# A change to a kernel

A Trainium2 kernel in raw Bass. Each change is traced through the code before it is run; then its result is given, and at the end why.

## The inputs

From the reference program:

~~~python
D_MODEL = 1024
BATCH = 1
SEQ = 1024
DEPTH = 2
CHUNK = 64
CONV_W = 4
EPS = 1e-6
F32 = jnp.float32
GDN_HEADS = 4
GDN_DK = 128
GDN_DV = 128
GDN_W = GDN_HEADS * GDN_DV
SSD_HEADS = 16
SSD_P = 64
SSD_N = 128
SSD_GROUPS = 2
SSD_W = SSD_HEADS * SSD_P
RET_HEADS = 4
RET_DK = 128
RET_DV = 128
RET_W = RET_HEADS * RET_DV
ROPE_BASE = 10000.0
MIX_W = GDN_W + SSD_W + RET_W
GDN_SIZES = [GDN_HEADS * GDN_DK, GDN_HEADS * GDN_DK, GDN_W, GDN_W, GDN_HEADS, GDN_HEADS]
SSD_SIZES = [SSD_W, SSD_GROUPS * SSD_N, SSD_GROUPS * SSD_N, SSD_W, SSD_HEADS]
RET_SIZES = [RET_HEADS * RET_DK, RET_HEADS * RET_DK, RET_W, RET_W]
IN_SIZES = GDN_SIZES + SSD_SIZES + RET_SIZES
N_IN = sum(IN_SIZES)
GDN_CONV_CH = 2 * GDN_HEADS * GDN_DK + GDN_W
SSD_CONV_CH = SSD_W + 2 * SSD_GROUPS * SSD_N
kernel_name = "hybrid_gdn_ssd_retention_parallel_groups"
_drawn_inputs = setup_inputs
def setup_inputs(seed: int = 0) -> dict:
    key = jax.random.key(seed)
    ks = jax.random.split(key, 16)
    nrm = jax.random.normal
    def inv_softplus_dt(k, shape):
        dt = jnp.exp(jax.random.uniform(k, shape, F32, np.log(1e-3), np.log(1e-1)))
        return dt + jnp.log(-jnp.expm1(-dt))
    return {
        "x": nrm(ks[0], (BATCH, SEQ, D_MODEL), F32),
        "pre_norm": 1.0 + 0.05 * nrm(ks[1], (DEPTH, D_MODEL), F32),
        "post_norm": 1.0 + 0.05 * nrm(ks[2], (DEPTH, D_MODEL), F32),
        "w_in": nrm(ks[3], (DEPTH, D_MODEL, N_IN), F32) * D_MODEL ** -0.5,
        "gdn_conv": nrm(ks[4], (DEPTH, CONV_W, GDN_CONV_CH), F32) * CONV_W ** -0.5,
        "gdn_A_log": jnp.log(jax.random.uniform(ks[5], (DEPTH, GDN_HEADS), F32, 1.0, 16.0)),
        "gdn_dt_bias": inv_softplus_dt(ks[6], (DEPTH, GDN_HEADS)),
        "gdn_norm": 1.0 + 0.05 * nrm(ks[7], (DEPTH, GDN_DV), F32),
        "ssd_conv": nrm(ks[8], (DEPTH, CONV_W, SSD_CONV_CH), F32) * CONV_W ** -0.5,
        "ssd_conv_b": 0.02 * nrm(ks[9], (DEPTH, SSD_CONV_CH), F32),
        "ssd_A_log": jnp.log(jax.random.uniform(ks[10], (DEPTH, SSD_HEADS), F32, 1.0, 16.0)),
        "ssd_dt_bias": inv_softplus_dt(ks[11], (DEPTH, SSD_HEADS)),
        "ssd_D": 1.0 + 0.1 * nrm(ks[12], (DEPTH, SSD_HEADS), F32),
        "ssd_norm": 1.0 + 0.05 * nrm(ks[13], (DEPTH, SSD_W), F32),
        "ret_norm": 1.0 + 0.05 * nrm(ks[14], (DEPTH, RET_DV), F32),
        "w_out": nrm(ks[15], (DEPTH, MIX_W, D_MODEL), F32) * MIX_W ** -0.5,
    }
def setup_inputs(seed=0):
    import zlib
    import numpy as np
    out = dict(_drawn_inputs(seed))
    spreads = {}
    factors = {'gdn_norm': 2.947, 'ret_norm': 3.054, 'ssd_conv_b': 3.076}
    for name, (base, spread) in spreads.items():
        noise = np.random.default_rng([zlib.crc32(name.encode()), seed]).standard_normal(out[name].shape)
        drawn = base * np.exp(spread * noise) if base else spread * noise
        out[name] = __import__('jax').numpy.asarray(drawn.astype(out[name].dtype))
    for name, factor in factors.items():
        out[name] = (out[name] * factor).astype(out[name].dtype)
    return out
~~~

## The kernel

This version passes the check below. Parts that the changes do not touch are left out, as marked.

~~~python
from contextlib import ExitStack
import numpy as np
import concourse.bass as bass
from concourse import mybir
ALU = mybir.AluOpType
ACT = mybir.ActivationFunctionType
F32 = mybir.dt.float32
F32R = mybir.dt.float32r
P = 128
D, SEQ, DEPTH = 1024, 1024, 2
HALF = 512
NT = HALF // P
KD = D // P
PARTS = DEPTH * SEQ // HALF
EPS = 1e-6
GH, SH, RH = 4, 16, 4
SG, SP = 2, 64
HG = SH // SG
DK = 128
NDEC = GH + SH
NSM = GH + NDEC
LEVELS = 7
TAPS = 4
GROUPS = 4
PC = 256
N_GDN_PC, N_GZ, N_BC, N_SZ, N_SX, N_RET = 6, 2, 2, 2, 2, 8
PIECES = ([("gz", 0)] + [("gdn", i) for i in range(4)] + [("gz", 1)] + [("gdn", i) for i in range(4, N_GDN_PC)]
# ... lines 28 to 30 left out
AT = {piece: i for i, piece in enumerate(PIECES)}
W_RING = 2
Q = KD
SBUF = 224 * 1024 - 1
UNITS = D // PC
SLOTS = 2
MIX_BANKS = (2, 3, 4, 5, 6)
LAM = [1.0 - 2.0 ** (-5.0 - h) for h in range(RH)]
C_ID, C_UP, C_LOW, C_ONE, C_PW = 0, 128, 256, 384, 512
C_PW2 = C_PW + 8
C_ZERO = C_PW2 + 8
C_LEV = C_ZERO + 4
C_DM = C_LEV + LEVELS * 128
C_QD = C_DM + RH * 128
C_KD = C_QD + RH * 128
C_END = C_KD + RH
ROPE = NT * (DK // 2 + DK)
Q_CONV, Q_BIAS, Q_PRE, Q_MIX = 0, 96, 108, 116
Q_END = Q_MIX + 16
R_A, R_DT, R_D, R_END = 0, NDEC, 2 * NDEC, 2 * NDEC + SH
def constants():
    c = np.zeros((P, C_END), np.float32)
    r = np.arange(P)
    c[:, C_ID:C_ID + P] = np.eye(P)
    c[:, C_UP:C_UP + P] = r[:, None] <= r[None, :]
    c[:, C_LOW:C_LOW + P] = r[:, None] > r[None, :]
    c[:, C_ONE:C_ONE + P] = 1.0
    for k in range(LEVELS):
        b = 1 << k
        same = (r[:, None] // (2 * b)) == (r[None, :] // (2 * b))
        upper = same & (r[:, None] // b % 2 == 0) & (r[None, :] // b % 2 == 1)
# ... lines 62 to 70 left out
    half = DK // 2
# ... lines 72 to 108 left out
def front_steps():
    out = []
    def add(step, *needs):
        out.append((step, needs))
# ... lines 113 to 120 left out
    for p in range(PARTS):
        for i, piece in enumerate(PIECES):
            for half in range(2):
# ... lines 124 to 148 left out
                        add(("small_turn", p))
                    if (i, half, q) == (2, 0, 3):
                        add(("small2", p))
                if (i, half) == (0, 1):
                    add(("small", p))
    return out
def make_plan():
    mix = [s for p in range(PARTS) for s in mixing_steps(p)]
    front = front_steps()
    plan, at, outs, tail = [], {}, [], []
    clock = {"pe": 0, "act": 0, "dve": 0, "pool": 0, "port": 0, "dma": 0, "table": None}
    def run(engine, work, *after, shared=False):
        begin = max([clock[engine], clock["port"] if shared else 0] + [at.get(e, 0) for e in after])
        clock[engine] = begin + work
        if shared:
            clock["port"] = begin + work - 100
        return clock[engine] + 60
    def act(work, *after, table=None):
        if table and table != clock["table"]:
            clock["table"] = table
            work += TABLE
        return run("act", work, *after)
    def dma(work, *after):
        return run("dma", work, *after) + 1700
    def load_piece(n, after=()):
        for half in range(2):
            at["w_in", n, half] = dma(MB if n // len(PIECES) % 2 else MB // 2, *after)
    def needs(step):
# ... lines 177 to 196 left out
        if k == "split_out":
            return [("raw", out_no(step))]
        if k in ("gdn_decay", "gdn_turn"):
            return [("small2", p) if k == "gdn_decay" else ("silu", 24 * p + 3 * r[0] + 2)]
        if k == "gdn_x0":
            return [("xt", p, r[0])]
        if k == "gdn_p":
# ... lines 204 to 222 left out
        if k == "x_turn":
            return [("silu", 24 * p + 19 + 4 * r[0])]
        if k == "ssd_l":
            return [("xt_ssd", p, *r)]
        if k == "ssd_exp":
            return [("ssd_diff", p, *r)]
        if k == "ssd_mask":
# ... lines 230 to 253 left out
    def play(step):
        k, p = step[:2]
        r = step[2:]
        after = needs(step)
        pe = lambda w: run("pe", w, *after, "banks")
        dve = lambda w, *e: run("dve", w, *e)
        both = lambda w, *e: run("dve", w, *e, shared=True)
        pool = lambda w, *e: run("pool", w, *e, shared=True)
        def mark(name, time):
            at[name] = time
        def put(name, time, engine, work):
            at["_"] = time
            at[name] = run(engine, work, "_")
# ... lines 267 to 286 left out
            mark("n", act(470, "n", table="exp"))
            mark(("small_turn", p), dve(4200, "n"))
        elif k == "small2":
            mark("n", pe(600))
            mark(("small2", p), act(620, "n", table="exp"))
        elif k == "proj":
            i, half, q = r
            n = len(PIECES) * p + i
            end = pe(SLICE)
# ... lines 296 to 331 left out
                    at["unit", u + 1] = dma(MB // 2, "n")
            mark(("acc", p, r[2]) if r[0] == GROUPS - 1 and r[1] == UNITS - 1 else "n", dve(640, "n"))
        elif k == "gdn_decay":
            mark("n", pe(4 * TURN))
            mark("n", dve(640, "n"))
            mark("n", both(640, "n"))
            mark("n", act(600, "n", table="exp"))
            mark(("et", p, r[0]), pool(1290, "n"))
        elif k == "gdn_turn":
            mark("n", pe(12 * TURN))
            mark("n", act(1100, "n"))
# ... lines 343 to 379 left out
            mark("n", pe(LINE) + 100)
            mark(("gdn_oo", p, r[0]), pe(LINE) + 100)
            mark(("state", p, *r), dve(300, "n"))
        elif k == "gdn_fin1":
            mark("n", dve(650, *after))
            both(650, "n")
            mark(("gdn_squares", p, r[0]), act(600, "n"))
        elif k in ("gdn_fin2", "ret_fin2"):
# ... lines 388 to 403 left out
                mark("n", pe(4 * TURN) + 100)
                mark(("xt_ssd", p, r[0], c), act(500, "n"))
        elif k == "ssd_l":
            mark("n", pe(8 * TURN))
            mark("x", both(600))
            pool(1050, "x")
            mark("n", dve(1250, "n"))
            mark(("ssd_diff", p, *r), both(700, "n"))
        elif k == "ssd_exp":
            mark(("ssd_exp", p, *r), act(1060, *after, table="exp"))
        elif k == "ssd_mask":
            mark(("ssd_lg", p, *r), both(1200, *after))
        elif k == "ssd_y":
            g, c = r
            mark("z", pe(4 * LINE))
            mark("y", pe(8 * LINE))
            mark("w", pe(4 * LINE))
            dve(640, "z")
            both(700)
            mark("x", pool(1050))
# ... lines 424 to 467 left out
    done, smalls = {("small", -1)}, -1
# ... lines 469 to 472 left out
    def bank_due(step):
        tags = [tag for pool, tag in bank_uses(step) if pool == "mix"]
        times = []
        for j, tag in enumerate(tags):
            n = len(held) + j - len(MIX_BANKS)
            if 0 <= n < len(held):
                times.append(at.get(("emptied", held[n]), FAR) - 440 * j)
        return max(times, default=0)
    def emit(step):
        plan.append(step)
        at["banks"] = bank_due(step)
        play(step)
        done.add(step)
        for pool, tag in bank_uses(step):
            if pool == "mix":
                held.append(tag)
                if (step[0], tag[-1]) != ("gdn_turn", "v"):
                    at["emptied", tag] = clock["act" if emptied_by_act(step, tag) else "dve"] + 60
        if step[0] == "gdn_x0":
            at["emptied", ("gdn_turn", *step[1:], "v")] = clock["dve"] + 60
        if step[0] == "split_small":
            nonlocal smalls
            smalls = step[1]
        for chain, s in side_steps(step):
            sides[chain].append(s)
        if step[0] == "out" and step[4] == NT // 2 - 1:
            p, u = divmod(out_no(step) + 1, GROUPS * UNITS)
            if p % 2 == 0 and p < PARTS:
                sides["unit"].append(("split_out", p, *divmod(u, UNITS)))
        if step[0] == "mix_turn":
            outs.extend(("out", *step[1:3], u, tp) for u in range(UNITS) for tp in range(NT // 2))
    def known(step):
        k, p = step[:2]
        r = step[2:]
        need = {"gdn_turn": lambda: half_after(p, AT["gdn", (3 * r[0] + 2) // 2], (3 * r[0] + 2) % 2),
                "gdn_decay": lambda: ("small2", p),
                "split_out": lambda: ("small2", p) if r == (0, 0) else None,
                "gdn_p": lambda: ("gdn_fin1", p, r[0] - 1) if r[1] == 1 and r[0] else None,
                "gdn_fin1": lambda: ("proj", p, AT["gz", r[0] // 2], 1, Q - 1),
# ... lines 512 to 525 left out
        return need is None or need in done
    def due(step):
        return max([at.get(e, 0) for e in needs(step)] + [bank_due(step)])
    mix_at = front_at = apart = 0
    while mix_at < len(mix) or front_at < len(front) or outs or turns or any(sides.values()):
# ... lines 531 to 540 left out
        step = mix[mix_at] if mix_at < len(mix) and known(mix[mix_at]) else None
# ... lines 542 to 546 left out
        wait = due(step) - now if step else OUT_WAIT + 1
        late = not front_needs and due(front[front_at][0]) > now + LATE
        stuck = any(n and n[0] not in ("split", "rescale") for n in front_needs) or front_at == len(front)
        unit = outs[0] if outs and ("small", smalls) in done and (outs[0][1] % 2 or ("split_out", *outs[0][1:4]) in done) else None
        if unit and due(unit) <= now + NEAR and (late or stuck or wait > OUT_WAIT and apart >= APART):
            emit(outs.pop(0))
            apart = 0
# ... lines 554 to 557 left out
        elif front_needs and front_needs[0] and front_needs[0][0] in ("split", "rescale"):
# ... lines 559 to 565 left out
    return plan
def emptied_by_act(step, tag):
    k = step[0]
    return (k in ("small", "small2", "gdn_x0", "x_turn") or k == "gdn_p" and tag != step
            or (k, tag[-1]) in (("gdn_turn", "q"), ("gdn_s", "q"), ("bc_turn", 0), ("ret_turn", "k")))
def half_after(p, i, half):
    return ("proj", p, i + half, 1 - half, Q - 1)
OUT_WAIT = 2500
LATE = 1000
SPLIT_FROM = 7
APART = 10
NEAR = 300
FAR = 1e12
SLICE, LINE, TURN, UNIT, TABLE, MB = 705, 224, 109, 24 * 119, 1283, 3200
TAIL = (PARTS * GROUPS - 1) * UNITS
def out_no(step):
    return (step[1] * GROUPS + step[2]) * UNITS + step[3]
def unit_split_no(u):
    return u - GROUPS * UNITS * ((u // (GROUPS * UNITS) + 1) // 2)
def split_no(n):
    return n - len(PIECES) * ((n // len(PIECES) + 1) // 2)
def loads_done(n):
    return sum(32 if m // len(PIECES) % 2 else 16 for m in range(n % W_RING, n + 1, W_RING))
def kept_done(n):
    return sum(32 for m in range(n % W_RING, n + 1, W_RING) if m // len(PIECES) % 2 == 0)
def slot_of(p, i, half):
    kind = PIECES[i][0]
    if kind == "gdn":
        return 10 * p + (2 * PIECES[i][1] + half) // 3
    if kind == "sx":
        return 10 * p + 4 + PIECES[i][1]
    if kind == "ret":
        return 10 * p + 6 + PIECES[i][1] // 2
    return None
def slot_reader(n):
    p, j = divmod(n, 10)
    if j < 4:
        return ("gdn_gram", p, j)
    if j < 6:
        return ("x_turn", p, j - 4)
    return ("ret_o", p, j - 6, NT - 1)
def gate_of(p, i):
    kind = PIECES[i][0]
    return {"gz": 4 * p, "sz": 4 * p + 1 + (PIECES[i][1] if kind == "sz" else 0), "ret": 4 * p + 3}.get(kind)
def frees(p, i, half):
    need = []
    n = slot_of(p, i, half)
    if n is not None and n >= SLOTS:
        need.append(slot_reader(n - SLOTS))
    g = gate_of(p, i)
    if g is not None and g >= 2:
        need.append(("mix_turn", (g - 2) // 4, (g - 2) % 4))
    if PIECES[i][0] == "bc" and p:
        need.append(("ssd_y", p - 1, SG - 1, NT - 1))
    return need
def no_state(step):
    return step[1] % 2 == 0 and step[3] == 0
def bank_uses(step):
    k = step[0]
    if k == "norm":
        return [("mix", (*step, j)) for j in range(2)]
    if k in ("small", "small_turn", "small2", "gdn_decay", "gdn_x0", "gdn_xx", "gdn_v"):
        return [("mix", step)]
    if k == "gdn_p":
        return [("mix", step)] + [("mix", (*step, "t"))] * (step[3] > 1)
# ... lines 631 to 645 left out
        return [("mix", (*step, j)) for j in range(2)]
    if k == "x_turn":
        return [("mix", (*step, c)) for c in range(NT)]
    if k == "ssd_l":
        return [("mix", (*step, j)) for j in range(2)]
    if k == "ssd_y":
        return [("mix", (*step, j)) for j in "zyw"]
    if k == "ret_turn":
# ... lines 654 to 659 left out
def hybrid_kernel(nc, x, w_in, w_small, w_out, cons, rope, pars, rows, post_norm, out):
# ... lines 661 to 668 left out
            counts[pool] += 1
    x1 = nc.dram_tensor("x_mid", (SEQ, D), F32, kind="Internal").ap()
    wo_split = nc.dram_tensor("wo_split", (GROUPS * UNITS, 2, P, 4 * PC), F32, kind="Internal").ap()
    w_split = nc.dram_tensor("w_split", (len(PIECES), 2, P, KD * PC), F32, kind="Internal").ap()
    with ExitStack() as ctx:
        def sb(name, *shape, dtype=F32):
            return ctx.enter_context(nc.sbuf_tensor(name, [P, *shape], dtype))
        def sem(name):
            return ctx.enter_context(nc.semaphore(name))
        ps = ctx.enter_context(nc.psum_tensor("ps", [P, 8, 512], F32))
        at = -(-(SBUF - nc.sbuf_bytes_remaining) // 32) * 32
# ... lines 680 to 685 left out
        con = sb("con", C_END)
# ... lines 687 to 705 left out
        dt = sb("dt", NT, NDEC)
        dg = sb("dg", NT, NDEC)
        dec = sb("dec", 3, NT, NDEC)
        cum = sb("cum", NT, NDEC)
        ss = sb("ss", 16)
        fss = sb("fss", NT)
        rs = sb("rs", 16)
# ... lines 713 to 717 left out
        et = sb("et", GH, NT, P)
# ... lines 719 to 723 left out
        flat = wk[:, :, :, :].rearrange("p a c n -> p (a c n)")
# ... lines 725 to 728 left out
        LGs = (flat[:, 4096:5120], flat[:, 5120:6144])
# ... lines 730 to 736 left out
        smT = flat[0:NSM, 2560:3072]
        small = flat[:, 3072:3072 + NT * NSM].rearrange("p (t n) -> p t n", t=NT)
        rot = raw[:, 0, 0:512]
        filled = [sem(f"filled{b}") for b in range(8)]
        emptied = [sem(f"emptied{b}") for b in range(8)]
        loaded = sem("consts_loaded")
        w_in_sem = [[sem(f"piece_loaded{i}_{j}") for j in range(2)] for i in range(W_RING)]
# ... lines 744 to 749 left out
        last_in = [sem(f"x_last_loaded{i}") for i in range(NT)]
        pars_in, later = sem("pars_loaded"), sem("later_consts_loaded")
        xf_in = sem("xf_loaded")
        x_stored = [sem(f"x_stored{t}") for t in range(NT)]
        rope_in, post_in = sem("rope_loaded"), sem("post_loaded")
        act_step, dve_step, pool_step = sem("act_step"), sem("dve_step"), sem("pool_step")
        names = ["nega_ready", "x_squares", "x_rstd", "x_normed", "sm_abs", "sm_exp", "sm_beta_exp", "sm_decays",
                 "conv_begun", "conv_done", "silu_done", "gdn_k_squares", "gdn_sums", "gdn_rstd", "gdn_diff", "gdn_exp", "gdn_et", "gdn_xt", "gdn_kq", "o_gated",
                 "gdn_used", "o_squares", "o_mean", "o_rstd", "o_mixed", "ssd_diff", "ssd_exp", "ssd_lg", "ssd_xdt", "ssd_xw", "ssd_xd",
                 "ssd_state", "ssd_ygated", "ssd_squares", "ssd_chunk_squares", "ssd_mean", "ssd_rstd", "ssd_mixed", "ret_rot", "ret_sum", "ret_kd",
                 "gdn_state", "ret_state", "f_squares", "f_rstd", "f_done",
                 "states_clear", "w_hi_ready", "w_lo_ready", "wsm_hi_ready", "wsm_lo_ready",
                 "wo_hi_ready", "wo_lo_ready", "mix_hi"]
        S = {n: sem(n) for n in names}
        ident = con[:, C_ID:C_ID + P]
        upper = con[:, C_UP:C_UP + P]
        lower = con[:, C_LOW:C_LOW + P]
        ones = con[:, C_ONE:C_ONE + P]
        pw = con[:, C_PW:C_PW + 8]
        pw2 = con[:, C_PW2:C_PW2 + 8]
        def bank(tag):
            return ps[:, bank_of[tag], :]
        def bank4(tag, n=NT):
            return bank(tag).rearrange("p (c n) -> p c n", c=n)
        def wait_filled(eng, tag):
            eng.wait_ge(filled[bank_of[tag]], use_of[tag] + 1)
        def wait_emptied(eng, tag):
            eng.wait_ge(emptied[bank_of[tag]], use_of[tag] + 1)
        def empty(ins, tag):
            ins.then_inc(emptied[bank_of[tag]], 1)
        def over_rows(a, n=NT):
            return a.unsqueeze(1).broadcast_to([P, n, a.shape[1]])
        def over_cols(a, m=P):
            return a.unsqueeze(2).broadcast_to([P, a.shape[1], m])
# ... lines 784 to 797 left out
        where = {s: i for i, s in enumerate(plan)}
        units, loads = [], []
# ... lines 800 to 832 left out
        for p in range(PARTS):
            loads.append((where["mix_turn", p, 2], p, ("post", p)))
            loads.append((where["gdn_decay", p, 0], p, ("rope", p)))
        loads.append((-3, PARTS, ("later", 0)))
        loads.sort()
        block = ctx.enter_context(nc.Block())
        def ssd_before(s):
            m = NT * (SG * s[1] + s[2]) + s[3] - 1
            return ("ssd_y", m // (NT * SG), m // NT % SG, m % NT)
        def slot_wait(eng, n):
            if n is None or n < SLOTS:
                return
            r = slot_reader(n - SLOTS)
            if r[0] == "gdn_gram":
                wait_filled(eng, (*r, 1))
                eng.wait_ge(S["gdn_kq"], GH * r[1] + r[2] + 1)
            elif r[0] == "x_turn":
                wait_filled(eng, (*r, NT - 1))
            else:
                wait_filled(eng, r)
        def gate_wait(eng, G):
            if G >= 2:
                wait_filled(eng, ("mix_turn", (G - 2) // 4, (G - 2) % 4, NT - 1))
        def x_rows(p, t):
            r = (p % 2) * HALF + t * P
            return (x if p < 2 else x1)[r:r + P, :]
        def tail_parts(u):
            at = (slice(None), u // 2, slice(u % 2 * 4 * PC, (u % 2 + 1) * 4 * PC))
            return w_hi[at], w_lo[at]
        def kept_units(n):
            return sum(units[m][0] == "out" and units[m][1] % 2 == 0 for m in range(n % 2, n + 1, 2))
        @block.sync
        def _(sp):
            for _, n, key in loads:
# ... lines 867 to 893 left out
                    if p:
                        sp.wait_ge(S["ret_sum"], 2 * RH * p)
                    sp.dma_start(rp[:], rope[p % 2]).then_inc(rope_in, 16)
                elif kind == "store":
                    t = key[2]
                    sp.wait_ge(S["f_done"], NT * p + t + 1)
                    r = (p % 2) * HALF + t * P
# ... lines 901 to 949 left out
        def loaded_unit(eng, u):
            n = unit_no[u]
            eng.wait_ge(wo_in[n % 2], 16 * (n // 2 + 1))
        def wsm_parts(p):
            r, n = unit_no["small", p] % 2, KD * NSM
            return wo[:, r, 0:n], wo_parts[:, r, 0:n], wo_parts[:, r, n:2 * n]
        @block.tensor
        def _(pe):
            last_use = {}
            def opened(tag):
                if use_of[tag]:
                    pe.wait_ge(emptied[bank_of[tag]], use_of[tag])
                return bank(tag)
            def close(ins, tag):
                ins.then_inc(filled[bank_of[tag]], 1)
            def mm(o, a, b, start=True, stop=True):
                return nc.tensor.matmul(o, a, b, start=start, stop=stop)
            def turn(o, a):
                return nc.tensor.transpose(o, a, ident)
            pe.wait_ge(loaded, 16)
            for s in plan:
# ... lines 971 to 995 left out
                elif k == "small2":
                    pe.wait_ge(S["sm_decays"], p + 1)
                    b = opened(s)
                    n = NT * NDEC
                    for j, m in enumerate((upper, lower, ones)):
                        i = mm(b[:, j * n:(j + 1) * n], m, dg[:].rearrange("p t n -> p (t n)"))
                    close(i, s)
                elif k == "proj":
# ... lines 1004 to 1055 left out
                            mm(o, m_hi, lo[:, kk, :], False, False)
                            i = mm(o, m_lo, hi[:, kk, :], False, kk == 3)
                    close(i, s)
                elif k == "gdn_decay":
                    h = s[2]
                    wait_emptied(pe, ("small2", p))
                    b = opened(s)
                    for c in range(NT):
                        i = turn(b[:, c * P:(c + 1) * P], cum[:, c, h:h + 1].broadcast_to([P, P]))
                    close(i, s)
                elif k == "gdn_turn":
                    h = s[2]
                    n = 10 * p + h
                    pe.wait_ge(S["silu_done"], 24 * p + 3 * h + 3)
                    for name in "kqv":
                        j = "qkv".index(name)
# ... lines 1072 to 1147 left out
                elif k == "mix_turn":
                    G = 4 * p + s[2]
# ... lines 1150 to 1172 left out
                elif k == "x_turn":
# ... lines 1174 to 1176 left out
                    for c in range(NT):
                        tag = (*s, c)
                        b = opened(tag)
                        for j in range(4):
                            i = turn(b[:, j * P:(j + 1) * P], slot[:, n % SLOTS, j * HALF + c * P:j * HALF + (c + 1) * P])
                        close(i, tag)
                elif k == "ssd_l":
                    g, c = s[2:]
                    for j in range(2):
                        tag = (*s, j)
                        b = opened(tag)
                        for hh in range(4):
                            h = GH + HG * g + 4 * j + hh
                            i = turn(b[:, hh * P:(hh + 1) * P], cum[:, c, h:h + 1].broadcast_to([P, P]))
                        close(i, tag)
                elif k == "ssd_y":
                    g, c = s[2:]
# ... lines 1194 to 1204 left out
                    LG = LGs[m % 2]
# ... lines 1206 to 1254 left out
        def _(dve):
            n_step = [0]
            def chain(ins):
                n_step[0] += 1
                ins.then_inc(dve_step, 1)
                dve.wait_ge(dve_step, n_step[0])
            tt, ts, stt = nc.vector.tensor_tensor, nc.vector.tensor_scalar, nc.vector.scalar_tensor_tensor
            def clear_states():
                nc.vector.memset(st_s[:].rearrange("p a b -> p (a b)"), 0.0).then_inc(S["states_clear"], 1)
            def mean_eps(src, dst, width, name):
                ts(dst, src, 1.0 / width, EPS, ALU.mult, ALU.add).then_inc(S[name], 1)
            def masked_gram(m, c):
                dve.wait_ge(S["ssd_exp"], m + 1)
                L3 = LGs[m % 2].rearrange("p (h n) -> p h n", h=HG)
                tt(L3, L3, over_rows(gT[:, c, :], HG), ALU.mult).then_inc(S["ssd_lg"], 1)
# ... lines 1270 to 1274 left out
            for s in plan:
# ... lines 1276 to 1363 left out
                        dve.sem_inc(S["ret_rot"], 1)
                elif k == "gdn_decay":
                    h = s[2]
                    wait_filled(dve, s)
                    empty(tt(et[:, h], bank4(s), over_cols(cum[:, :, h]), ALU.subtract), s)
                    wait_emptied(dve, s)
                    ts(et[:, h], et[:, h], 0.0, None, ALU.min).then_inc(S["gdn_diff"], 1)
                elif k == "gdn_turn":
                    h = s[2]
                    n = GH * p + h
# ... lines 1374 to 1386 left out
                    chain(nc.vector.tensor_reduce(gss[:, 4:8], junk[:, 0, :].rearrange("p (c n) -> p c n", c=NT),
                                                  mybir.AxisListType.X, ALU.add))
                    ts(gss[:, 4:8], gss[:, 4:8], EPS, None, ALU.add).then_inc(S["gdn_sums"], 1)
                    tag = (*s, "k")
                    empty(tt(kdc, bank4(tag), over_cols(dec[:, 1, :, h]), ALU.mult), tag)
                elif k == "gdn_gram":
                    h = s[2]
                    n = GH * p + h
                    own = sc[:, n % 2]
                    if n == 0:
                        dve.wait_ge(later, 16 * DEPTH)
                    dve.wait_ge(S["gdn_et"], n + 1)
                    tag = (*s, 0)
                    wait_filled(dve, tag)
                    for c in range(NT):
# ... lines 1402 to 1533 left out
                elif k == "ssd_y":
                    g, c = s[2:]
                    m = NT * (SG * p + g) + c
                    G = 4 * p + 1 + g
# ... lines 1538 to 1565 left out
                elif k == "ssd_l":
# ... lines 1567 to 1573 left out
                        dve.wait_ge(S["ssd_xw"], m - 1)
                        wait_filled(dve, (*ssd_before(ssd_before(s)), "y"))
                    tt(v8(xdt[m % 2]), v8(xt[:, c, :]), per_head(dt[:, c, heads]), ALU.mult).then_inc(S["ssd_xdt"], 1)
                    for j in range(2):
                        tag = (*s, j)
                        wait_filled(dve, tag)
                        own = slice(GH + HG * g + 4 * j, GH + HG * g + 4 * j + 4)
                        empty(tt(LGs[m % 2][:, j * 512:(j + 1) * 512].rearrange("p (h n) -> p h n", h=4), bank4(tag),
                                 over_cols(cum[:, c, own]), ALU.subtract), tag)
                    wait_emptied(dve, tag)
                    ts(LGs[m % 2], LGs[m % 2], 0.0, None, ALU.min).then_inc(S["ssd_diff"], 1)
                elif k == "ssd_mask":
                    g, c = s[2:]
# ... lines 1587 to 1620 left out
        def _(act):
            A = nc.scalar.activation
            n_step = [0]
            def chain(ins):
                n_step[0] += 1
                ins.then_inc(act_step, 1)
                act.wait_ge(act_step, n_step[0])
            silu_at = None
            junk_read = []
            def square_into_junk(read_by):
                if junk_read:
                    act.wait_ge(*junk_read.pop())
                junk_read.append(read_by)
# ... lines 1634 to 1637 left out
            for s in plan:
# ... lines 1639 to 1645 left out
                    A(junk[:].rearrange("p a b -> p (a b)"), x_tile(n), ACT.Square, accum_out=xss[:, 2 * (n % 2):2 * (n % 2) + 1]).then_inc(S["x_squares"], 1)
# ... lines 1647 to 1649 left out
                    A(x_tile(n), x_tile(n), ACT.Copy, scale=xrs[:, n % 2:n % 2 + 1]).then_inc(S["x_normed"], 1)
# ... lines 1651 to 1690 left out
                elif k == "split_small":
                    loaded_unit(act, ("small", p))
                    w, _, hi = wsm_parts(p)
                    A(hi, w, ACT.Copy).then_inc(S["wsm_hi_ready"], 1)
                elif k == "small2":
                    wait_filled(act, s)
                    A(cum[:].rearrange("p t n -> p (t n)"), bank(s)[:, 0:NT * NDEC], ACT.Copy)
                    empty(A(dec[:].rearrange("p j t n -> p (j t n)"), bank(s)[:, 0:3 * NT * NDEC], ACT.Exp), s)
                elif k == "proj" and s[4] == Q - 1:
                    i, half = s[2], s[3]
                    tag = s[:4]
# ... lines 1702 to 1726 left out
                    elif kind in ("gz", "sz"):
                        j = PIECES[i][-1]
                        G = gate_of(p, i)
# ... lines 1730 to 1732 left out
                    elif PIECES[i][1] % 2:
                        h = PIECES[i][1] // 2
                        G = gate_of(p, i)
# ... lines 1736 to 1799 left out
                elif k == "ssd_exp":
                    g, c = s[2:]
                    m = NT * (SG * p + g) + c
                    LG = LGs[m % 2]
                    act.wait_ge(S["ssd_diff"], m + 1)
                    A(LG, LG, ACT.Exp).then_inc(S["ssd_exp"], 1)
                elif k == "ssd_norm1":
                    n = SG * p + s[2]
                    G = 4 * p + 1 + s[2]
# ... lines 1809 to 1815 left out
                elif k == "ssd_norm3":
                    n = SG * p + s[2]
                    G = 4 * p + 1 + s[2]
# ... lines 1819 to 1844 left out
        def _(pool):
            tt, ts = nc.gpsimd.tensor_tensor, nc.gpsimd.tensor_scalar
            n_step = [0]
            def chain(ins):
                n_step[0] += 1
                ins.then_inc(pool_step, 1)
                pool.wait_ge(pool_step, n_step[0])
            pool.wait_ge(loaded, 16)
            for s in plan:
                k, p = s[0], s[1]
                if k == "scale":
# ... lines 1856 to 1859 left out
                    if n > 1:
                        pool.wait_ge(S["x_normed"], n - 1)
                    tt(xrs[:, r:r + 1], xss[:, 2 * r + 1:2 * r + 2], pw[:, 0:1], ALU.pow).then_inc(S["x_rstd"], 1)
                elif k == "gdn_decay":
                    h = s[2]
                    pool.wait_ge(S["gdn_exp"], GH * p + h + 1)
                    tt(et[:, h], et[:, h], over_rows(upper), ALU.mult).then_inc(S["gdn_et"], 1)
                elif k == "gdn_turn":
                    n = GH * p + s[2]
                    pool.wait_ge(S["gdn_sums"], n + 1)
                    if n:
                        wait_emptied(pool, ("gdn_turn", (n - 1) // GH, (n - 1) % GH, "v"))
# ... lines 1872 to 1881 left out
                    nc.gpsimd.tensor_copy(qr.rearrange("p c n -> p (c n)"), own[:, 0:HALF]).then_inc(S["gdn_kq"], 1)
# ... lines 1883 to 1934 left out
def kernel(**inputs):
# ... lines 1936 to 1939 left out
    at = np.cumsum([0, 512, 512, 512, 512, 4, 4, 1024, 256, 256, 1024, 16, 512, 512, 512, 512])
# ... lines 1941 to 1972 left out
    args = [nc.dram_tensor(k, v.shape, mybir.dt.from_np(v.dtype), kind="ExternalInput").ap() for k, v in arrays.items()]
    out = nc.dram_tensor("out_0", (SEQ, D), F32, kind="ExternalOutput").ap()
# ... lines 1975 to 1978 left out
~~~

## The check

Each version is built for the chip and then run in the instruction-level simulator with its race detector on. The run must end, and the outputs must be finite and agree with the reference within bounds. A version can fail by a data race, a semaphore race, a deadlock, NaN or inf, wrong values, a read of memory that it has not written, or a refusal by the build. The simulator fills memory that was never written with NaN and refuses most reads of bytes that still belong to an earlier tile.

## Change 1, to the kernel above

~~~diff
--- before.py
+++ after.py
@@ -36,7 +36,7 @@
 SLOTS = 2
 MIX_BANKS = (2, 3, 4, 5, 6)
 LAM = [1.0 - 2.0 ** (-5.0 - h) for h in range(RH)]
-C_ID, C_UP, C_LOW, C_ONE, C_PW = 0, 128, 256, 384, 512
+C_ID, C_UP, C_HIDE, C_ONE, C_PW = 0, 128, 256, 384, 512
 C_PW2 = C_PW + 8
 C_ZERO = C_PW2 + 8
 C_LEV = C_ZERO + 4
@@ -53,7 +53,7 @@
     r = np.arange(P)
     c[:, C_ID:C_ID + P] = np.eye(P)
     c[:, C_UP:C_UP + P] = r[:, None] <= r[None, :]
-    c[:, C_LOW:C_LOW + P] = r[:, None] > r[None, :]
+    c[:, C_HIDE:C_HIDE + P] = np.where(r[:, None] > r[None, :], -1e30, 0.0)
     c[:, C_ONE:C_ONE + P] = 1.0
     for k in range(LEVELS):
         b = 1 << k
@@ -149,6 +149,8 @@
                         add(("small_turn", p))
                     if (i, half, q) == (2, 0, 3):
                         add(("small2", p))
+                    if (i, half, q) == (2, 0, 6):
+                        add(("cum_turn", p))
                 if (i, half) == (0, 1):
                     add(("small", p))
     return out
@@ -197,7 +199,9 @@
         if k == "split_out":
             return [("raw", out_no(step))]
         if k in ("gdn_decay", "gdn_turn"):
-            return [("small2", p) if k == "gdn_decay" else ("silu", 24 * p + 3 * r[0] + 2)]
+            return [("et_in", p) if k == "gdn_decay" else ("silu", 24 * p + 3 * r[0] + 2)]
+        if k == "cum_turn":
+            return [("small2", p)]
         if k == "gdn_x0":
             return [("xt", p, r[0])]
         if k == "gdn_p":
@@ -223,7 +227,7 @@
         if k == "x_turn":
             return [("silu", 24 * p + 19 + 4 * r[0])]
         if k == "ssd_l":
-            return [("xt_ssd", p, *r)]
+            return [("xt_ssd", p, *r), ("lg_in", p, *r)]
         if k == "ssd_exp":
             return [("ssd_diff", p, *r)]
         if k == "ssd_mask":
@@ -287,8 +291,15 @@
             mark("n", act(470, "n", table="exp"))
             mark(("small_turn", p), dve(4200, "n"))
         elif k == "small2":
-            mark("n", pe(600))
+            mark("n", pe(500))
+            mark("n", act(250, "n"))
+            mark("n", dve(250, "n"))
             mark(("small2", p), act(620, "n", table="exp"))
+        elif k == "cum_turn":
+            mark("n", pe(TURN))
+            mark("n", act(350, "n"))
+            mark("n", dma(100, "n"))
+            mark(("et_in", p), dma(MB, "n"))
         elif k == "proj":
             i, half, q = r
             n = len(PIECES) * p + i
@@ -332,11 +343,8 @@
                     at["unit", u + 1] = dma(MB // 2, "n")
             mark(("acc", p, r[2]) if r[0] == GROUPS - 1 and r[1] == UNITS - 1 else "n", dve(640, "n"))
         elif k == "gdn_decay":
-            mark("n", pe(4 * TURN))
-            mark("n", dve(640, "n"))
-            mark("n", both(640, "n"))
-            mark("n", act(600, "n", table="exp"))
-            mark(("et", p, r[0]), pool(1290, "n"))
+            mark("n", dve(1040, *after))
+            mark(("et", p, r[0]), act(600, "n", table="exp"))
         elif k == "gdn_turn":
             mark("n", pe(12 * TURN))
             mark("n", act(1100, "n"))
@@ -380,6 +388,9 @@
             mark("n", pe(LINE) + 100)
             mark(("gdn_oo", p, r[0]), pe(LINE) + 100)
             mark(("state", p, *r), dve(300, "n"))
+            if r == (GH - 1, NT - 1):
+                for c in range(2):
+                    at["lg_in", p, 0, c] = dma(MB // 2, ("gdn_oo", p, r[0]))
         elif k == "gdn_fin1":
             mark("n", dve(650, *after))
             both(650, "n")
@@ -404,10 +415,9 @@
                 mark("n", pe(4 * TURN) + 100)
                 mark(("xt_ssd", p, r[0], c), act(500, "n"))
         elif k == "ssd_l":
-            mark("n", pe(8 * TURN))
-            mark("x", both(600))
+            mark("x", both(600, *after))
             pool(1050, "x")
-            mark("n", dve(1250, "n"))
+            mark("n", dve(1250))
             mark(("ssd_diff", p, *r), both(700, "n"))
         elif k == "ssd_exp":
             mark(("ssd_exp", p, *r), act(1060, *after, table="exp"))
@@ -417,6 +427,8 @@
             g, c = r
             mark("z", pe(4 * LINE))
             mark("y", pe(8 * LINE))
+            if NT * g + c + 2 < NT * SG:
+                at["lg_in", p, (NT * g + c + 2) // NT, (c + 2) % NT] = dma(MB // 2, "y")
             mark("w", pe(4 * LINE))
             dve(640, "z")
             both(700)
@@ -505,7 +517,7 @@
         k, p = step[:2]
         r = step[2:]
         need = {"gdn_turn": lambda: half_after(p, AT["gdn", (3 * r[0] + 2) // 2], (3 * r[0] + 2) % 2),
-                "gdn_decay": lambda: ("small2", p),
+                "gdn_decay": lambda: ("cum_turn", p),
                 "split_out": lambda: ("small2", p) if r == (0, 0) else None,
                 "gdn_p": lambda: ("gdn_fin1", p, r[0] - 1) if r[1] == 1 and r[0] else None,
                 "gdn_fin1": lambda: ("proj", p, AT["gz", r[0] // 2], 1, Q - 1),
@@ -547,7 +559,7 @@
         wait = due(step) - now if step else OUT_WAIT + 1
         late = not front_needs and due(front[front_at][0]) > now + LATE
         stuck = any(n and n[0] not in ("split", "rescale") for n in front_needs) or front_at == len(front)
-        unit = outs[0] if outs and ("small", smalls) in done and (outs[0][1] % 2 or ("split_out", *outs[0][1:4]) in done) else None
+        unit = outs[0] if outs and ("small", smalls) in done and (outs[0][2] or not outs[0][1] or ("final", outs[0][1] - 1, NT - 1) in done) and (outs[0][1] % 2 or ("split_out", *outs[0][1:4]) in done) else None
         if unit and due(unit) <= now + NEAR and (late or stuck or wait > OUT_WAIT and apart >= APART):
             emit(outs.pop(0))
             apart = 0
@@ -566,7 +578,7 @@
     return plan
 def emptied_by_act(step, tag):
     k = step[0]
-    return (k in ("small", "small2", "gdn_x0", "x_turn") or k == "gdn_p" and tag != step
+    return (k in ("small", "small2", "cum_turn", "gdn_x0", "x_turn") or k == "gdn_p" and tag != step
             or (k, tag[-1]) in (("gdn_turn", "q"), ("gdn_s", "q"), ("bc_turn", 0), ("ret_turn", "k")))
 def half_after(p, i, half):
     return ("proj", p, i + half, 1 - half, Q - 1)
@@ -624,7 +636,7 @@
     k = step[0]
     if k == "norm":
         return [("mix", (*step, j)) for j in range(2)]
-    if k in ("small", "small_turn", "small2", "gdn_decay", "gdn_x0", "gdn_xx", "gdn_v"):
+    if k in ("small", "small_turn", "small2", "cum_turn", "gdn_x0", "gdn_xx", "gdn_v"):
         return [("mix", step)]
     if k == "gdn_p":
         return [("mix", step)] + [("mix", (*step, "t"))] * (step[3] > 1)
@@ -646,8 +658,6 @@
         return [("mix", (*step, j)) for j in range(2)]
     if k == "x_turn":
         return [("mix", (*step, c)) for c in range(NT)]
-    if k == "ssd_l":
-        return [("mix", (*step, j)) for j in range(2)]
     if k == "ssd_y":
         return [("mix", (*step, j)) for j in "zyw"]
     if k == "ret_turn":
@@ -669,6 +679,7 @@
             counts[pool] += 1
     x1 = nc.dram_tensor("x_mid", (SEQ, D), F32, kind="Internal").ap()
     wo_split = nc.dram_tensor("wo_split", (GROUPS * UNITS, 2, P, 4 * PC), F32, kind="Internal").ap()
+    cum_rows = nc.dram_tensor("cum_rows", (PARTS, NT * NDEC, P), F32, kind="Internal").ap()
     w_split = nc.dram_tensor("w_split", (len(PIECES), 2, P, KD * PC), F32, kind="Internal").ap()
     with ExitStack() as ctx:
         def sb(name, *shape, dtype=F32):
@@ -706,7 +717,7 @@
         dt = sb("dt", NT, NDEC)
         dg = sb("dg", NT, NDEC)
         dec = sb("dec", 3, NT, NDEC)
-        cum = sb("cum", NT, NDEC)
+        cum = sb("cum", NT * NDEC)
         ss = sb("ss", 16)
         fss = sb("fss", NT)
         rs = sb("rs", 16)
@@ -737,6 +748,9 @@
         smT = flat[0:NSM, 2560:3072]
         small = flat[:, 3072:3072 + NT * NSM].rearrange("p (t n) -> p t n", t=NT)
         rot = raw[:, 0, 0:512]
+        cum_t = flat[0:NT * NDEC, 2560:2560 + P]
+        cum_g = cum[:, 0:GH * NT].rearrange("p (h c) -> p h c", h=GH)
+        cum_s = cum[:, GH * NT:].rearrange("p (c n) -> p c n", c=NT)
         filled = [sem(f"filled{b}") for b in range(8)]
         emptied = [sem(f"emptied{b}") for b in range(8)]
         loaded = sem("consts_loaded")
@@ -750,11 +764,13 @@
         last_in = [sem(f"x_last_loaded{i}") for i in range(NT)]
         pars_in, later = sem("pars_loaded"), sem("later_consts_loaded")
         xf_in = sem("xf_loaded")
+        cum_stored, et_in = sem("cum_rows_stored"), sem("gdn_rows_loaded")
+        lg_in = [sem(f"ssd_rows_loaded{i}") for i in range(2)]
         x_stored = [sem(f"x_stored{t}") for t in range(NT)]
         rope_in, post_in = sem("rope_loaded"), sem("post_loaded")
         act_step, dve_step, pool_step = sem("act_step"), sem("dve_step"), sem("pool_step")
-        names = ["nega_ready", "x_squares", "x_rstd", "x_normed", "sm_abs", "sm_exp", "sm_beta_exp", "sm_decays",
-                 "conv_begun", "conv_done", "silu_done", "gdn_k_squares", "gdn_sums", "gdn_rstd", "gdn_diff", "gdn_exp", "gdn_et", "gdn_xt", "gdn_kq", "o_gated",
+        names = ["nega_ready", "x_squares", "x_rstd", "x_normed", "sm_abs", "sm_exp", "sm_beta_exp", "sm_decays", "cum_ready", "suffix_ready",
+                 "conv_begun", "conv_done", "silu_done", "gdn_k_squares", "gdn_sums", "gdn_rstd", "gdn_diff", "gdn_exp", "gdn_xt", "gdn_kq", "o_gated",
                  "gdn_used", "o_squares", "o_mean", "o_rstd", "o_mixed", "ssd_diff", "ssd_exp", "ssd_lg", "ssd_xdt", "ssd_xw", "ssd_xd",
                  "ssd_state", "ssd_ygated", "ssd_squares", "ssd_chunk_squares", "ssd_mean", "ssd_rstd", "ssd_mixed", "ret_rot", "ret_sum", "ret_kd",
                  "gdn_state", "ret_state", "f_squares", "f_rstd", "f_done",
@@ -763,7 +779,7 @@
         S = {n: sem(n) for n in names}
         ident = con[:, C_ID:C_ID + P]
         upper = con[:, C_UP:C_UP + P]
-        lower = con[:, C_LOW:C_LOW + P]
+        hide = con[:, C_HIDE:C_HIDE + P]
         ones = con[:, C_ONE:C_ONE + P]
         pw = con[:, C_PW:C_PW + 8]
         pw2 = con[:, C_PW2:C_PW2 + 8]
@@ -833,6 +849,12 @@
         for p in range(PARTS):
             loads.append((where["mix_turn", p, 2], p, ("post", p)))
             loads.append((where["gdn_decay", p, 0], p, ("rope", p)))
+            loads.append((where["cum_turn", p], p, ("cum_store", p)))
+            loads.append((max(where["cum_turn", p], where["ssd_y", p - 1, SG - 1, NT - 1] if p else 0), p, ("et_rows", p)))
+            for g in range(SG):
+                for c in range(NT):
+                    m = NT * g + c
+                    loads.append((where[("ssd_y", p, (m - 2) // NT, (m - 2) % NT) if m >= 2 else ("gdn_o", p, GH - 1, NT - 1)], m, ("lg_rows", p, g, c)))
         loads.append((-3, PARTS, ("later", 0)))
         loads.sort()
         block = ctx.enter_context(nc.Block())
@@ -894,6 +916,26 @@
                     if p:
                         sp.wait_ge(S["ret_sum"], 2 * RH * p)
                     sp.dma_start(rp[:], rope[p % 2]).then_inc(rope_in, 16)
+                elif kind == "cum_store":
+                    wait_emptied(sp, ("cum_turn", p))
+                    sp.dma_start(cum_rows[p], cum_t).then_inc(cum_stored, 16)
+                elif kind == "et_rows":
+                    sp.wait_ge(cum_stored, 16 * (p + 1))
+                    if p:
+                        wait_filled(sp, ("ssd_y", p - 1, SG - 1, NT - 1, "w"))
+                        sp.wait_ge(S["ssd_ygated"], NT * SG * p)
+                    sp.dma_start(et[:].rearrange("p h c n -> p (h c n)"),
+                                 cum_rows[p, 0:NT * GH, :].rearrange("r n -> (r n)").partition_broadcast(P)).then_inc(et_in, 16)
+                elif kind == "lg_rows":
+                    g, c = key[2:]
+                    if n >= 2:
+                        wait_filled(sp, ("ssd_y", p, (n - 2) // NT, (n - 2) % NT, "y"))
+                    else:
+                        wait_filled(sp, ("gdn_oo", p, GH - 1))
+                        if n == 0:
+                            sp.wait_ge(cum_stored, 16 * (p + 1))
+                    r0 = NT * GH + SH * c + HG * g
+                    sp.dma_start(LGs[n % 2], cum_rows[p, r0:r0 + HG, :].rearrange("r n -> (r n)").partition_broadcast(P)).then_inc(lg_in[n % 2], 16)
                 elif kind == "store":
                     t = key[2]
                     sp.wait_ge(S["f_done"], NT * p + t + 1)
@@ -997,7 +1039,7 @@
                     pe.wait_ge(S["sm_decays"], p + 1)
                     b = opened(s)
                     n = NT * NDEC
-                    for j, m in enumerate((upper, lower, ones)):
+                    for j, m in enumerate((upper, ones)):
                         i = mm(b[:, j * n:(j + 1) * n], m, dg[:].rearrange("p t n -> p (t n)"))
                     close(i, s)
                 elif k == "proj":
@@ -1056,13 +1098,10 @@
                             mm(o, m_hi, lo[:, kk, :], False, False)
                             i = mm(o, m_lo, hi[:, kk, :], False, kk == 3)
                     close(i, s)
-                elif k == "gdn_decay":
-                    h = s[2]
+                elif k == "cum_turn":
                     wait_emptied(pe, ("small2", p))
                     b = opened(s)
-                    for c in range(NT):
-                        i = turn(b[:, c * P:(c + 1) * P], cum[:, c, h:h + 1].broadcast_to([P, P]))
-                    close(i, s)
+                    close(turn(b[0:NT * NDEC, 0:P], cum[:]), s)
                 elif k == "gdn_turn":
                     h = s[2]
                     n = 10 * p + h
@@ -1179,15 +1218,6 @@
                         b = opened(tag)
                         for j in range(4):
                             i = turn(b[:, j * P:(j + 1) * P], slot[:, n % SLOTS, j * HALF + c * P:j * HALF + (c + 1) * P])
-                        close(i, tag)
-                elif k == "ssd_l":
-                    g, c = s[2:]
-                    for j in range(2):
-                        tag = (*s, j)
-                        b = opened(tag)
-                        for hh in range(4):
-                            h = GH + HG * g + 4 * j + hh
-                            i = turn(b[:, hh * P:(hh + 1) * P], cum[:, c, h:h + 1].broadcast_to([P, P]))
                         close(i, tag)
                 elif k == "ssd_y":
                     g, c = s[2:]
@@ -1364,10 +1394,15 @@
                         dve.sem_inc(S["ret_rot"], 1)
                 elif k == "gdn_decay":
                     h = s[2]
-                    wait_filled(dve, s)
-                    empty(tt(et[:, h], bank4(s), over_cols(cum[:, :, h]), ALU.subtract), s)
-                    wait_emptied(dve, s)
-                    ts(et[:, h], et[:, h], 0.0, None, ALU.min).then_inc(S["gdn_diff"], 1)
+                    dve.wait_ge(et_in, 16 * (p + 1))
+                    wait_emptied(dve, ("small2", p))
+                    for c in range(NT):
+                        ins = stt(et[:, h, c, :], et[:, h, c, :], cum_g[:, h, c:c + 1], hide, ALU.subtract, ALU.add)
+                    ins.then_inc(S["gdn_diff"], 1)
+                elif k == "small2":
+                    dve.wait_ge(S["cum_ready"], p + 1)
+                    tt(dec[:, 1, :, 0:GH], dec[:, 1, :, 0:GH], cum_g.rearrange("p h c -> p c h"), ALU.subtract)
+                    tt(dec[:, 1, :, GH:], dec[:, 1, :, GH:], cum_s, ALU.subtract).then_inc(S["suffix_ready"], 1)
                 elif k == "gdn_turn":
                     h = s[2]
                     n = GH * p + h
@@ -1388,6 +1423,8 @@
                                                   mybir.AxisListType.X, ALU.add))
                     ts(gss[:, 4:8], gss[:, 4:8], EPS, None, ALU.add).then_inc(S["gdn_sums"], 1)
                     tag = (*s, "k")
+                    if h == 0:
+                        dve.wait_ge(cum_stored, 16 * (p + 1))
                     empty(tt(kdc, bank4(tag), over_cols(dec[:, 1, :, h]), ALU.mult), tag)
                 elif k == "gdn_gram":
                     h = s[2]
@@ -1395,7 +1432,7 @@
                     own = sc[:, n % 2]
                     if n == 0:
                         dve.wait_ge(later, 16 * DEPTH)
-                    dve.wait_ge(S["gdn_et"], n + 1)
+                    dve.wait_ge(S["gdn_exp"], n + 1)
                     tag = (*s, 0)
                     wait_filled(dve, tag)
                     for c in range(NT):
@@ -1574,13 +1611,9 @@
                         dve.wait_ge(S["ssd_xw"], m - 1)
                         wait_filled(dve, (*ssd_before(ssd_before(s)), "y"))
                     tt(v8(xdt[m % 2]), v8(xt[:, c, :]), per_head(dt[:, c, heads]), ALU.mult).then_inc(S["ssd_xdt"], 1)
-                    for j in range(2):
-                        tag = (*s, j)
-                        wait_filled(dve, tag)
-                        own = slice(GH + HG * g + 4 * j, GH + HG * g + 4 * j + 4)
-                        empty(tt(LGs[m % 2][:, j * 512:(j + 1) * 512].rearrange("p (h n) -> p h n", h=4), bank4(tag),
-                                 over_cols(cum[:, c, own]), ALU.subtract), tag)
-                    wait_emptied(dve, tag)
+                    dve.wait_ge(lg_in[m % 2], 16 * (m // 2 + 1))
+                    L3 = LGs[m % 2].rearrange("p (h n) -> p h n", h=HG)
+                    chain(tt(L3, L3, over_cols(cum_s[:, c, HG * g:HG * (g + 1)]), ALU.subtract))
                     ts(LGs[m % 2], LGs[m % 2], 0.0, None, ALU.min).then_inc(S["ssd_diff"], 1)
                 elif k == "ssd_mask":
                     g, c = s[2:]
@@ -1694,8 +1727,17 @@
                     A(hi, w, ACT.Copy).then_inc(S["wsm_hi_ready"], 1)
                 elif k == "small2":
                     wait_filled(act, s)
-                    A(cum[:].rearrange("p t n -> p (t n)"), bank(s)[:, 0:NT * NDEC], ACT.Copy)
-                    empty(A(dec[:].rearrange("p j t n -> p (j t n)"), bank(s)[:, 0:3 * NT * NDEC], ACT.Exp), s)
+                    n = NT * NDEC
+                    sums = bank(s)[:, 0:n].rearrange("p (t n) -> p t n", t=NT)
+                    A(cum_g, sums[:, :, 0:GH].rearrange("p c h -> p h c"), ACT.Copy)
+                    A(cum_s, sums[:, :, GH:], ACT.Copy)
+                    A(dec[:, 1].rearrange("p t n -> p (t n)"), bank(s)[:, n:2 * n], ACT.Copy).then_inc(S["cum_ready"], 1)
+                    A(dec[:, 0::2].rearrange("p j t n -> p j (t n)"), bank(s)[:, 0:2 * n].rearrange("p (j n) -> p j n", j=2), ACT.Exp)
+                    act.wait_ge(S["suffix_ready"], p + 1)
+                    empty(A(dec[:, 1], dec[:, 1], ACT.Exp), s)
+                elif k == "cum_turn":
+                    wait_filled(act, s)
+                    empty(A(cum_t, bank(s)[0:NT * NDEC, 0:P], ACT.Copy), s)
                 elif k == "proj" and s[4] == Q - 1:
                     i, half = s[2], s[3]
                     tag = s[:4]
@@ -1860,10 +1902,6 @@
                     if n > 1:
                         pool.wait_ge(S["x_normed"], n - 1)
                     tt(xrs[:, r:r + 1], xss[:, 2 * r + 1:2 * r + 2], pw[:, 0:1], ALU.pow).then_inc(S["x_rstd"], 1)
-                elif k == "gdn_decay":
-                    h = s[2]
-                    pool.wait_ge(S["gdn_exp"], GH * p + h + 1)
-                    tt(et[:, h], et[:, h], over_rows(upper), ALU.mult).then_inc(S["gdn_et"], 1)
                 elif k == "gdn_turn":
                     n = GH * p + s[2]
                     pool.wait_ge(S["gdn_sums"], n + 1)
~~~

### Trace

1. The hunks, in order.
- Constants: `C_LOW` becomes `C_HIDE`, holding -1e30 where row > column; `lower` becomes `hide`.
- Planner: new step `cum_turn`, new needs and costs, a stricter `unit` condition; `gdn_decay` and `ssd_l` lose their PSUM banks, `cum_turn` gains one.
- New DRAM tensor `cum_rows` (4, 80, 128); `cum` becomes flat [128, 80]; views `cum_t`, `cum_g`, `cum_s`.
- Semaphores `cum_stored`, `et_in`, `lg_in[0..1]`, `cum_ready`, `suffix_ready` added; `gdn_et` removed.
- SP: `cum_store`, `et_rows`, `lg_rows` DMAs into `cum_rows`, `et`, `LGs`.
- PE: `small2` does two matmuls; `cum_turn` is one transpose; the `ssd_l` transposes go.
- DVE: new `gdn_decay`, new `small2`, a `cum_stored` wait in `gdn_turn`, `gdn_gram` on `gdn_exp`, new `ssd_l`.
- ACT: `small2` rewritten, `cum_turn` added. Pool: `gdn_decay` removed.

2. Layout of `cum`. NT·NDEC = 80. `cum_g` is columns 0..15 as (h c), `cum_s` columns 16..79 as (c n). After the transpose, row r of `cum_rows[p]` is column r of `cum`. `et_rows` takes rows 0..15 into `et` as (h c n), 2048 floats, matching. `lg_rows` takes `r0 = 16 + 16c + 8g`, from 16 up to 72, eight rows ending at 80, 1024 floats into `LGs`. Indices agree.

3. Values. `dec[:, 0::2]` gets exp of prefix and total, as slots 0 and 2 did. `dec[:, 1]` is total minus prefix, the sum over later rows that `lower` gave. In `gdn_decay`, `et[r, n] = cum[n] - cum[r] + hide`, and exp of -1e30 gives 0 for r > n, where `upper` masked. The dropped `min` is harmless for r ≤ n, where the difference is at most zero up to rounding. Everything stays finite.

4. ACT and DVE in `small2`. `cum_ready` rides on the third copy; DVE waits `cum_ready >= p + 1`, subtracts on disjoint columns, raises `suffix_ready`; ACT waits on it, then exponentiates and empties the bank. The Trainium skill, "PSUM — Partial Sum Buffer", gives ScalarE and VectorE strict FIFO queues, so the last increment is taken to cover the earlier instructions. DVE touches no PSUM here. PE `cum_turn` waits `wait_emptied(pe, ("small2", p))` before reading `cum`.

5. The `lg_in` count. The SP uses `n = NT*g + c` in 0..7, four loads per slot per part. DVE uses `m // 2 + 1`; the line setting `m` in `ssd_l` is left out, but the neighbouring steps print `m = NT * (SG * p + g) + c`. For p=0, m=0 waits 16. For p=1, m=8 waits 80, four earlier loads plus one. For p=3, m=31 waits 256 on slot 1, sixteen loads. Slot parity agrees, as 8p is even.

6. Overwriting `LGs[n % 2]`. For n ≥ 2 the SP waits for bank `"y"` of step n−2 to be filled, the same wait DVE used for its own write. For n = 0, 1 it waits on `("gdn_oo", p, 3)`, a PE event only. `flat` is an alias of `wk`, which the GDN steps may also use at 4096..6144; those views are left out. Before, DVE wrote `LGs` in its own stream after all its GDN work. Now a DMA writes, so any DVE, ACT or Pool access to those bytes that outlives the `gdn_oo` fill would race. The question stays open on unprinted lines.

7. `cum_t = flat[0:80, 2560:2688]` overlaps `smT = flat[0:24, 2560:3072]`. ACT writes `cum_t` after `cum_turn` is filled, which PE issues after its `small_turn` reads: ordered. The store reads `cum_t`, and later writers of these bytes must follow `cum_stored`. The added `dve.wait_ge(cum_stored, ...)` stands before the `kdc` write, and DVE `gdn_decay` waits on `et_in`, whose DMA waited on `cum_stored`. Which GDN views cover 2560..2688 and who writes them is left out. The write of `cum_t` in part p+1 sits in the front stream, under the same lifetime as `smT`, written shortly before.

8. Overwriting `et` for p ≥ 1. The DMA waits for the last `ssd_y` `"w"` bank of part p−1 and `ssd_ygated >= 8p`, which suggests SSD reuses `et`; both engines are past their GDN reads by then. Whether the retention steps of part p−1 also use `et` is not printed. For p = 0 nothing earlier is shown touching it.

9. Rewriting `cum` in part p+1. ACT writes after PE `small2`, which waits `sm_decays >= p + 1`. Does that follow DVE's `ssd_l` reads of `cum_s` in part p? DVE read `cum[:, c, own]` at the same point, and if `sm_decays` is raised by DVE later in its stream the order holds; that line is left out. The same applies to `dec[:, 1]`.

10. Removed waits. `ssd_l` on DVE lost the filled waits that tied it to ACT's write of `cum`; DVE passed `cum_ready` earlier in the part, which closes it. `gdn_gram` waits `gdn_exp >= n + 1`, the last writer of `et[:, h]` now. In `gdn_turn`, `dec[:, 1]` is read after `gdn_decay` waited on `small2` emptied, given that `where["gdn_decay", p, 0]` precedes it in the mix order, which is left out.

11. Semaphores. `cum_stored` for p+1 is issued on SP after every SP wait for p. DVE's wait in `gdn_turn` of part p precedes its `small2` of p+1 only if the plan orders them so, which step 9 also requires. `et_in` for p+1 follows `ssd_ygated`, behind DVE's waits. `lg_in[slot]` next rises after `"y"`, which needs DVE's `ssd_lg`, behind the wait. One DMA per semaphore is in flight, as "DMA: Bandwidth & Descriptors" in the Trainium skill asks.

12. Deadlock on SP. Loads sort by plan position, and each new load waits on steps at or before its position. `gdn_oo` for head 3 must lie no later than `("gdn_o", p, 3, 3)`; the planner marks it in that step. For p ≥ 1 `et_rows` sorts after the last `ssd_y` of p−1 and before `gdn_decay` of p in mix order. Ties break on number and key name: at `cum_turn`, `"cum_store"` sorts before `"et_rows"`. No cycle shows.

13. Legality. The DMA source repeats over partitions, which that page allows; the partition dimension is outermost, rows are contiguous. The transpose writes 80 partitions by 128 fp32. `stt` has both SBUF inputs and its scalar starting at partition 0. SBUF use is unchanged. Six semaphores come, one goes.

14. Weighing. No printed line yields a certain fault; counts, layout and values hold. The open risks are races on the aliased `flat`: the `lg_rows` DMA for n = 0, 1, closed by `wait_filled(sp, ("gdn_oo", p, GH - 1))` only if PE's fill follows every user of those bytes, then the store's read of `cum_t`, closed by `dve.wait_ge(cum_stored, 16 * (p + 1))`. The forecast is a pass, with a data race as the main alternative.

Verdict before the run: it passes the check (chance of passing: 60 in 100).

### Result

The version passed the check.

## Why change 1 passed

A near version failed with a data race:

~~~text
PsumBankConflict: PSUM bank conflict (core 0): DVE READ(ps) and the earlier Activation READ(ps) both use PSUM bank 2, partitions 0-31, and nothing orders them: the earlier instruction is Activation instruction #43 and engine DVE is only synchronized with Activation instructions through #42.
Prior Instruction I-23915 : ACT Activation out=[dt.float32@dec_set:[[240, 128], [160, 2], [1, 80]]] in=[dt.float32@ps_set+1024:[[4096, 128], [1, 160]], 0, 1, 0] func=ActivationFunctionType.Exp 
[cut]
~~~

From that version to this one:

~~~diff
--- before.py
+++ after.py
@@ -1401,10 +1401,7 @@
                     ins.then_inc(S["gdn_diff"], 1)
                 elif k == "small2":
-                    n = NT * NDEC
                     dve.wait_ge(S["cum_ready"], p + 1)
-                    wait_filled(dve, s)
-                    total = bank(s)[:, n:2 * n].rearrange("p (t n) -> p t n", t=NT)
-                    tt(dec[:, 1, :, 0:GH], total[:, :, 0:GH], cum_g.rearrange("p h c -> p c h"), ALU.subtract)
-                    tt(dec[:, 1, :, GH:], total[:, :, GH:], cum_s, ALU.subtract).then_inc(S["suffix_ready"], 1)
+                    tt(dec[:, 1, :, 0:GH], dec[:, 1, :, 0:GH], cum_g.rearrange("p h c -> p c h"), ALU.subtract)
+                    tt(dec[:, 1, :, GH:], dec[:, 1, :, GH:], cum_s, ALU.subtract).then_inc(S["suffix_ready"], 1)
                 elif k == "gdn_turn":
                     h = s[2]
@@ -1734,5 +1731,6 @@
                     sums = bank(s)[:, 0:n].rearrange("p (t n) -> p t n", t=NT)
                     A(cum_g, sums[:, :, 0:GH].rearrange("p c h -> p h c"), ACT.Copy)
-                    A(cum_s, sums[:, :, GH:], ACT.Copy).then_inc(S["cum_ready"], 1)
+                    A(cum_s, sums[:, :, GH:], ACT.Copy)
+                    A(dec[:, 1].rearrange("p t n -> p (t n)"), bank(s)[:, n:2 * n], ACT.Copy).then_inc(S["cum_ready"], 1)
                     A(dec[:, 0::2].rearrange("p j t n -> p j (t n)"), bank(s)[:, 0:2 * n].rearrange("p (j n) -> p j n", j=2), ACT.Exp)
                     act.wait_ge(S["suffix_ready"], p + 1)
~~~

The weakest place was `small2`, where VectorE now subtracts the prefix from the total while ScalarE is still reading the step's PSUM bank. In the near version VectorE read `total = bank(s)[:, n:2 * n]` behind only `cum_ready` and `wait_filled(dve, s)`. `cum_ready` rode on the `cum_s` copy, and ScalarE's next instruction, the `ACT.Exp` into `dec[:, 0::2]`, read columns 0..159 of the same bank. The message names that pair: the Activation with `out=dec_set:[[240, 128], [160, 2], [1, 80]]` is instruction #43, while DVE was synchronized only through #42.

The deciding rule is in the message: two engines on one bank × quadrant with nothing ordering them conflict, reads against reads included; the Trainium skill, "PSUM — Partial Sum Buffer", says that two engines there at once collide, reads against reads included. The two agree that reads against reads count.

The version that passed adds `A(dec[:, 1]..., bank(s)[:, n:2 * n], ACT.Copy).then_inc(S["cum_ready"], 1)`. VectorE then subtracts in place on `dec[:, 1]` and `cum_g`/`cum_s`, all in SBUF, so ScalarE is the bank's only reader. The concurrent Exp writes `dec` columns 0..79 and 160..239, VectorE 80..159. `act.wait_ge(S["suffix_ready"], p + 1)` orders the last Exp, which also empties the bank. The chip was not run.

The trace in hindsight. Step 4 decided it: "DVE touches no PSUM here", with `cum_ready` on the third copy, closes the conflict the near version met, though the bank rule went unstated. Counts in steps 2 and 5 hold: rows 16..79, waits 16, 80, 256. Steps 5 to 12 rested partly on left-out lines: `m` in `ssd_l`, the views of `flat`, reuse of `et` (a guess in step 8), `sm_decays`, the mix order, `gdn_oo`. Step 14 ranked the `LGs` and `cum_t` aliases as the main risks; the run settles both, and the rewriting of `cum` and `et`, for the simulator's detector alone. Step 4 took a last increment to cover earlier instructions from queue order; the simulator accepted it, the chip was not run.

To carry over. When a change gives a second engine work on a PSUM result, list every access to that bank by each engine and check that each pair of different engines in one quadrant is ordered, reads against reads included. Copying the needed columns to SBUF on the engine that already reads the bank removes the pair.
